# A change to a kernel

A Trainium2 kernel in Tile. Each change is traced through the code before it is run; then its result is given, and at the end why.

## The reference

~~~python
import jax, jax.numpy as jnp
from jax import lax
import numpy as np
D_MODEL = 2048
BATCH = 1
SEQ = 1024
DEPTH = 1
DEC_BATCH = 8
DEC_SEQ = 16
PAST_LEN = 1024
CHUNK = 64
Q_BLOCK = 128
HEAD_DIM = 128
SB_HEADS = 8
RET_HEADS = 8
SB_WIDTH = SB_HEADS * HEAD_DIM
RET_WIDTH = RET_HEADS * HEAD_DIM
MIX_WIDTH = SB_WIDTH + RET_WIDTH
IN_WIDTH = 4 * SB_WIDTH + 4 * RET_WIDTH
ROPE_BASE = 10000.0
EPS = 1e-6
kernel_name = "sandwich_hymba_stickbreak_retention_step"
def rms_norm(x, g):
    xf = x.astype(jnp.float32)
    y = xf * lax.rsqrt(jnp.mean(xf * xf, axis=-1, keepdims=True) + EPS)
    return (y * g.astype(jnp.float32)).astype(x.dtype)
def head_rms_norm(o, g, dtype):
    b, t, h, d = o.shape
    of = o.astype(jnp.float32)
    y = of * lax.rsqrt(jnp.mean(of * of, axis=-1, keepdims=True) + EPS)
    y = y.reshape(b, t, h * d) * g.astype(jnp.float32)
    return y.astype(dtype)
def rope(x, pos):
    half = HEAD_DIM // 2
    inv = ROPE_BASE ** (-jnp.arange(half, dtype=jnp.float32) / half)
    ang = pos.astype(jnp.float32)[:, None] * inv[None, :]
    cos = jnp.cos(ang)[None, :, None, :]
    sin = jnp.sin(ang)[None, :, None, :]
    xf = x.astype(jnp.float32)
    x1, x2 = xf[..., :half], xf[..., half:]
    out = jnp.concatenate([x1 * cos - x2 * sin, x1 * sin + x2 * cos], axis=-1)
    return out.astype(x.dtype)
def project(h, w_in, pos):
    b, t, _ = h.shape
    p = jnp.einsum('btd,de->bte', h, w_in)
    widths = [SB_WIDTH] * 4 + [RET_WIDTH] * 4
    splits = list(np.cumsum(widths)[:-1])
    q_sb, k_sb, v_sb, gate_sb, q_r, k_r, v_r, gate_r = jnp.split(p, splits, axis=-1)
    heads = lambda a, nh: a.reshape(b, t, nh, HEAD_DIM)
    q_sb, k_sb, v_sb = heads(q_sb, SB_HEADS), heads(k_sb, SB_HEADS), heads(v_sb, SB_HEADS)
    q_r = rope(heads(q_r, RET_HEADS), pos)
    k_r = rope(heads(k_r, RET_HEADS), pos) * (HEAD_DIM ** -0.5)
    v_r = heads(v_r, RET_HEADS)
    return q_sb, k_sb, v_sb, gate_sb, q_r, k_r, v_r, gate_r
def stick_breaking_block(q, k, v, q_start):
    tq, tk = q.shape[1], k.shape[1]
    z = jnp.einsum('bqhd,bkhd->bhqk', q.astype(jnp.float32), k.astype(jnp.float32)) * (HEAD_DIM ** -0.5)
    q_pos = q_start + jnp.arange(tq)
    k_pos = jnp.arange(tk)
    strict = (k_pos[None, :] < q_pos[:, None])[None, None]
    log_beta = jax.nn.log_sigmoid(z)
    log_keep = jnp.where(strict, jax.nn.log_sigmoid(-z), 0.0)
    later = lax.cumsum(log_keep, axis=3, reverse=True) - log_keep
    a = jnp.where(strict, jnp.exp(log_beta + later), 0.0)
    return jnp.einsum('bhqk,bkhd->bqhd', a.astype(v.dtype), v)
def retention_chunk(q, k, v, s, log_gamma):
    n = q.shape[1]
    idx = jnp.arange(n, dtype=jnp.float32)
    lg = log_gamma[:, None]
    decay_read = jnp.exp(lg * (idx + 1.0))
    decay_write = jnp.exp(lg * (jnp.float32(n) - 1.0 - idx))
    intra = jnp.exp(lg[:, :, None] * jnp.abs(idx[:, None] - idx[None, :]))
    qf, kf, vf = q.astype(jnp.float32), k.astype(jnp.float32), v.astype(jnp.float32)
    sf = s.astype(jnp.float32)
    scores = jnp.einsum('bihd,bjhd->bhij', qf, kf) * intra[None]
    o = jnp.einsum('bhij,bjhe->bihe', scores, vf)
    o = o + jnp.einsum('bihd,bhde->bihe', qf, sf) * decay_read.T[None, :, :, None]
    s_new = sf * jnp.exp(lg * jnp.float32(n))[None, :, :, None] + jnp.einsum('bjhd,hj,bjhe->bhde', kf, decay_write, vf)
    return o.astype(v.dtype), s_new.astype(s.dtype)
def retention_prompt(q, k, v, s0, log_gamma):
    b, t, h, d = q.shape
    nc = t // CHUNK
    to_chunks = lambda a: a.reshape(b, nc, CHUNK, h, d).transpose(1, 0, 2, 3, 4)
    def step(s, qkv):
        qc, kc, vc = qkv
        o, s = retention_chunk(qc, kc, vc, s, log_gamma)
        return s, o
    s_fin, o = lax.scan(step, s0, (to_chunks(q), to_chunks(k), to_chunks(v)))
    return o.transpose(1, 0, 2, 3, 4).reshape(b, t, h, d), s_fin
def merge(o_sb, o_r, gate_sb, gate_r, g_sb, g_r, w_out):
    y_sb = head_rms_norm(o_sb, g_sb, gate_sb.dtype) * jax.nn.silu(gate_sb)
    y_r = head_rms_norm(o_r, g_r, gate_r.dtype) * jax.nn.silu(gate_r)
    y = jnp.concatenate([y_sb, y_r], axis=-1)
    return jnp.einsum('bte,ed->btd', y, w_out)
def setup_inputs(seed: int = 0) -> dict:
    key = jax.random.key(seed)
    ks = jax.random.split(key, 11)
    f32 = jnp.float32
    nrm = jax.random.normal
    return {
        "x_prompt": nrm(ks[0], (BATCH, SEQ, D_MODEL), f32),
        "x_sample": nrm(ks[1], (DEC_BATCH, DEC_SEQ, D_MODEL), f32),
        "cache_sb_k": nrm(ks[2], (DEPTH, DEC_BATCH, PAST_LEN, SB_HEADS, HEAD_DIM), f32),
        "cache_sb_v": nrm(ks[3], (DEPTH, DEC_BATCH, PAST_LEN, SB_HEADS, HEAD_DIM), f32),
        "state_ret": nrm(ks[4], (DEPTH, DEC_BATCH, RET_HEADS, HEAD_DIM, HEAD_DIM), f32),
        "norm_pre": 1.0 + 0.05 * nrm(ks[5], (DEPTH, D_MODEL), f32),
        "w_in": nrm(ks[6], (DEPTH, D_MODEL, IN_WIDTH), f32) * (D_MODEL ** -0.5),
        "sb_head_norm": 1.0 + 0.05 * nrm(ks[7], (DEPTH, SB_WIDTH), f32),
        "ret_head_norm": 1.0 + 0.05 * nrm(ks[8], (DEPTH, RET_WIDTH), f32),
        "w_out": nrm(ks[9], (DEPTH, MIX_WIDTH, D_MODEL), f32) * (MIX_WIDTH ** -0.5),
        "norm_post": 1.0 + 0.05 * nrm(ks[10], (DEPTH, D_MODEL), f32),
    }
def reference(x_prompt, x_sample, cache_sb_k, cache_sb_v, state_ret,
              norm_pre, w_in, sb_head_norm, ret_head_norm, w_out, norm_post):
    log_gamma = jnp.log(1.0 - 2.0 ** (-5.0 - jnp.arange(RET_HEADS, dtype=jnp.float32)))
    t_p = x_prompt.shape[1]
    t_s = x_sample.shape[1]
    past = cache_sb_k.shape[2]
    pos_p = jnp.arange(t_p, dtype=jnp.int32)
    pos_s = past + jnp.arange(t_s, dtype=jnp.int32)
    xp, xs = x_prompt, x_sample
    kp_l, vp_l, sp_l, ks_l, vs_l, ss_l = [], [], [], [], [], []
    for l in range(DEPTH):
        h = rms_norm(xp, norm_pre[l])
        q_sb, k_sb, v_sb, gate_sb, q_r, k_r, v_r, gate_r = project(h, w_in[l], pos_p)
        blocks = []
        for i0 in range(0, t_p, Q_BLOCK):
            i1 = min(i0 + Q_BLOCK, t_p)
            blocks.append(stick_breaking_block(q_sb[:, i0:i1], k_sb[:, :i1], v_sb[:, :i1], i0))
        o_sb = jnp.concatenate(blocks, axis=1)
        s0 = jnp.zeros((xp.shape[0], RET_HEADS, HEAD_DIM, HEAD_DIM), state_ret.dtype)
        o_r, s_p = retention_prompt(q_r, k_r, v_r, s0, log_gamma)
        out = merge(o_sb, o_r, gate_sb, gate_r, sb_head_norm[l], ret_head_norm[l], w_out[l])
        xp = xp + rms_norm(out, norm_post[l])
        kp_l.append(k_sb)
        vp_l.append(v_sb)
        sp_l.append(s_p)
        h = rms_norm(xs, norm_pre[l])
        q_sb, k_sb, v_sb, gate_sb, q_r, k_r, v_r, gate_r = project(h, w_in[l], pos_s)
        k_all = jnp.concatenate([cache_sb_k[l].astype(k_sb.dtype), k_sb], axis=1)
        v_all = jnp.concatenate([cache_sb_v[l].astype(v_sb.dtype), v_sb], axis=1)
        o_sb = stick_breaking_block(q_sb, k_all, v_all, past)
        o_r, s_s = retention_chunk(q_r, k_r, v_r, state_ret[l], log_gamma)
        out = merge(o_sb, o_r, gate_sb, gate_r, sb_head_norm[l], ret_head_norm[l], w_out[l])
        xs = xs + rms_norm(out, norm_post[l])
        ks_l.append(k_sb)
        vs_l.append(v_sb)
        ss_l.append(s_s)
    return (xp, xs, jnp.stack(kp_l), jnp.stack(vp_l), jnp.stack(sp_l),
            jnp.stack(ks_l), jnp.stack(vs_l), jnp.stack(ss_l))
_drawn_inputs = setup_inputs
def setup_inputs(seed=0):
    import zlib
    import numpy as np
    out = dict(_drawn_inputs(seed))
    spreads = {}
    factors = {}
    for name, (base, spread) in spreads.items():
        noise = np.random.default_rng([zlib.crc32(name.encode()), seed]).standard_normal(out[name].shape)
        drawn = base * np.exp(spread * noise) if base else spread * noise
        out[name] = __import__('jax').numpy.asarray(drawn.astype(out[name].dtype))
    for name, factor in factors.items():
        out[name] = (out[name] * factor).astype(out[name].dtype)
    return out
~~~

## The kernel

This version passes the check below. Parts that the changes do not touch are left out, as marked.

~~~python
import math
from contextlib import ExitStack, nullcontext
import concourse.bass as bass
import concourse.tile as tile
from concourse import mybir
from concourse._compat import with_exitstack
from concourse.masks import make_identity
F32 = mybir.dt.float32
F32R = mybir.dt.float32r
AF = mybir.ActivationFunctionType
ALU = mybir.AluOpType
PSUM = bass.MemoryType.PSUM
DRAM = bass.MemoryType.DRAM
P = 128
D = 2048
KT = D // P
H = 8
# ... lines 18 to 20 left out
PT = 8
NT = PT + 1
SAMPLE = PT
WQ = 4
# ... lines 25 to 27 left out
PRE_CUT = 8
PRE_G = 2
D_REST = 8
# ... lines 31 to 44 left out
D_RO = (32, 30)
D_RI = (30, 30)
D_TO = (40, 40)
D_TI = (30, 34)
# ... lines 49 to 54 stand in the diff
@with_exitstack
def tile_hybrid_step(
    ctx: ExitStack,
    tc: tile.TileContext,
# ... lines 59 to 81 left out
):
    nc = tc.nc
    GROUPS = (
        dict(tiles=(0, 1, 2, 3, SAMPLE), pieces=((0, 256), (256, 384))),
        dict(tiles=(4, 5, 6, 7), pieces=((0, 512),)),
# ... lines 87 to 92 left out
    NMAX = GROUPS[0]["n"]
    xs_flat = x_sample.rearrange("b t d -> (b t) d")
    ys_flat = y_sample.rearrange("b t d -> (b t) d")
    def x_rows(t):
        return x_prompt[0, t * P : (t + 1) * P, :] if t < PT else xs_flat
    def y_rows(t):
        return y_prompt[0, t * P : (t + 1) * P, :] if t < PT else ys_flat
    const = ctx.enter_context(tc.tile_pool(name="const", bufs=1))
    scr = ctx.enter_context(tc.tile_pool(name="scr", bufs=1, space=DRAM))
    mp = ctx.enter_context(tc.tile_pool(name="mp", bufs=1))
    wp = ctx.enter_context(tc.tile_pool(name="wp", bufs=4))
    accp = ctx.enter_context(tc.tile_pool(name="accp", bufs=2, space=PSUM))
# ... lines 105 to 108 left out
    dec = const.tile([P, H, 8], F32, name="dec")
    gains = const.tile([P, 2, H], F32, name="gains")
    NB_TOK = GROUPS[1]["n"]
    s_h = scr.tile([P, KT, NB_TOK], F32, name="s_h")
    s_k = [scr.tile([P, NB_TOK], F32, name=f"s_k{h}") for h in range(H)]
    s_v = [scr.tile([P, 4, P], F32, name=f"s_v{h}") for h in range(H)]
    s_S = [scr.tile([P, P], F32, name=f"s_S{h}") for h in range(H)]
# ... lines 116 to 122 stand in the diff
        nc.scalar.activation(hi, src, AF.Copy)
        nc.vector.tensor_tensor(lo, src, hi.bitcast(F32), ALU.subtract)
    def inv_rms(pool, ssq, n, name):
        shape = list(ssq.shape)
# ... lines 127 to 129 left out
        nc.vector.tensor_scalar(v, ssq, 1.0 / n, EPS, ALU.mult, ALU.add)
        nc.scalar.activation(r, v, AF.Sqrt)
        nc.vector.reciprocal(r, r)
        nc.vector.tensor_tensor(u, r, r, ALU.mult)
        nc.vector.tensor_tensor(u, u, v, ALU.mult)
        nc.vector.tensor_scalar(u, u, -0.5, 1.5, ALU.mult, ALU.add)
        nc.vector.tensor_tensor(r, r, u, ALU.mult)
# ... lines 137 to 140 left out
    product = [None]
    AFTER = mybir.DependencyInfo(mybir.DependencyClass.NoSync, mybir.DependencyReason.DATA)
    def place(inst):
        if product[0] is not None:
            tc.add_manual_dep(inst.ins, product[0].ins.name, AFTER, reason="placed behind a product")
    class Job:
        def __init__(self, steps, after=0):
            self.steps, self.at, self.done = steps, clock[0] + after, False
            jobs.append(self)
    def tick():
        clock[0] += 1
        for job in jobs:
            if job.at <= clock[0]:
                wait = next(job.steps, None)
                jobs.remove(job)
                if wait is None:
                    job.done = True
                else:
                    job.at = clock[0] + wait
                    jobs.append(job)
                return
    def drain(job):
        while job is not None and not job.done:
            tick()
    def moving_part(pool, n, q):
        return [pool.tile([P, WQ, n], F32R, name=f"m{s}{q}", tag=f"m{s}{q}") for s in "hl"]
    def moving(pool, n):
        return [list(x) for x in zip(*(moving_part(pool, n, q) for q in range(KT // WQ)))]
    def load_block(main, k, at, src):
        q, j = divmod(k, WQ)
        for o, m, ap in src(k):
            place(nc.sync.dma_start(main[1][q][:, j, at + o : at + o + m].bitcast(F32), ap))
    def cut_part(main, q, at, n):
        for j in range(0, WQ, 2):
            hi, lo = (x[q][:, j : j + 2, at : at + n] for x in main)
            place(nc.scalar.activation(hi, lo.bitcast(F32), AF.Copy))
            nc.vector.tensor_tensor(lo, lo.bitcast(F32), hi.bitcast(F32), ALU.subtract)
    FULL = "rq rk rv rg ret q k v sg", "rq rk rg ret q k sg"
    order = {
        0: [(step, h) for h in range(H) for step in FULL[h % 2].split()],
        1: [
# ... lines 182 to 189 stand in the diff
    TOGETHER = {(0, "k", 7): ("sg",), (1, "rq", 0): ("rk", "rg", "k"), (1, "rg", 7): ("sg",)}
    REFILL = {
        0: {5: (("load", 0), ("load", 1)), 6: (("split", 0),), 7: (("split", 1),)},
        1: {2: (("load", 2),), 4: (("load", 3),), 6: (("split", 2),), 7: (("split", 3),)},
        2: {5: (("load", 0),), 6: (("load", 1),), 7: (("split", 0),)},
        3: {0: (("split", 1),), 1: (("load", 2),), 2: (("load", 3),)},
    }
    COLUMN = {"q": 0, "k": 1, "v": 2, "sg": 3, "rq": 4, "rk": 5, "rv": 6, "rg": 7}
    col = lambda i, h: i * H * P + h * P
    def column_load(name, k0, k, col, width):
        def load():
            wr = wp.tile([P, k, width], F32, name=name, tag="wr")
            rows = slice(k0 * P, (k0 + k) * P)
            last_load[0] = nc.sync.dma_start(
                wr, w_in[0, rows, col : col + width].rearrange("(k p) e -> p k e", p=P)
            )
            return wr
        return load
    def both_load(k, lo):
        def load():
            wr = wp.tile([P, 2, 2 * P], F32, name="wrx", tag="wr")
            both = w_in[0, k * P : (k + 1) * P, :].rearrange("p (c e) -> p c e", c=2)
            last_load[0] = nc.sync.dma_start(wr, both[:, :, lo : lo + 2 * P])
            return wr
        return load
    def panel_load(k, lo, width):
        def load():
            wr = wp.tile([P, width], F32, name="wr3", tag="wr")
            last_load[0] = nc.sync.dma_start(wr, w_out[0, k * P : (k + 1) * P, lo : lo + width])
# ... lines 219 to 226 stand in the diff
        if step in ("v", "rv"):
            return [column_load("wrn", 2 * w, 2, at, 2 * P) for w in range(KT // 2)]
        return [column_load("wr", w * WQ, WQ, at, P) for w in range(KT // WQ)]
    last_load = [None]
    to_load = []
    for gi in range(2):
        skip = []
        for step, h in order[gi][1 - gi :]:
            if step == "ret" or (step, h) in skip:
                continue
            group = (step,) + TOGETHER.get((gi, step, h), ())
# ... lines 238 to 245 left out
    def mixed_load(name, u, k):
        if name in "123":
            rows, c = {"1": (k, 2 * u), "2": (H + k, 2 * u), "3": (H + k, 2 * u + 1)}[name]
            return panel_load(rows, c * 512, 512)
        def load():
            wr = wp.tile([P, 512], F32, name="wrt", tag="wr")
# ... lines 252 to 257 left out
    def take_w():
        return to_load.pop(0)()
    def load_w(first=None, part=range(KT // WQ)):
        for w in part:
            wr = first[w]() if first else take_w()
            wh = wp.tile([P, WQ, P], F32R, name="wh", tag="wh")
            wl = wp.tile([P, WQ, P], F32R, name="wl", tag="wl")
            split(wh, wl, wr)
            yield w, wh, wl
    def products(mov, acc, pieces, w, wh, wl):
        hi, lo = mov
        for j in range(WQ):
            for n, (lhs, rhs) in enumerate(((wh, hi), (wh, lo), (wl, hi))):
                for a, (o, m) in zip(acc, pieces):
                    last = nc.tensor.matmul(
# ... lines 273 to 281 left out
    def acc_banks(pieces):
        return [accp.tile([P, 512], F32, name=f"acc{i}", tag=f"acc{i}") for i in range(len(pieces))]
    def project(pieces, mov):
        acc = acc_banks(pieces)
        for w, wh, wl in load_w():
# ... lines 287 to 305 left out
        run.update(after=main, load=begin, split=lambda q: cut_part(main, q, 0, n))
    def project_rows(g, mov, dst, off):
        hi, lo = mov
        nt = len(g["tiles"])
        banks = [
            accp.tile([P, 2, 2 * P], F32, name=f"accn{b}", tag=f"acc{b % 2}") for b in range((nt + 1) // 2)
        ]
        for w in range(KT // 2):
            wr = take_w()
            wh = wp.tile([P, 2, 2 * P], F32R, name="whn", tag="wh")
            wl = wp.tile([P, 2, 2 * P], F32R, name="wln", tag="wl")
# ... lines 317 to 333 left out
        for b, bank in enumerate(banks):
# ... lines 335 to 338 left out
    def project_both(mov):
        hi, lo = mov
        banks = [accp.tile([P, 512], F32, name=f"accx{t}", tag=f"acc{1 - t // 2}") for t in range(4)]
        for k in range(KT):
            wr = take_w().rearrange("p c e -> p (c e)")
            wh = wp.tile([P, 4 * P], F32R, name="whx", tag="wh")
            wl = wp.tile([P, 4 * P], F32R, name="wlx", tag="wl")
# ... lines 346 to 355 left out
    with ExitStack() as s1:
        tp = s1.enter_context(tc.tile_pool(name="tp", bufs=1))
        ep = s1.enter_context(tc.tile_pool(name="ep", bufs=1))
        def evac_split(acc, hi, lo, off=0):
# ... lines 360 to 365 left out
        def gate(acc, tag):
# ... lines 367 to 383 left out
        def first_inputs(g, mov, acc):
            rq = rope(acc, "rq", *ropes)
# ... lines 386 to 394 left out
        mov = moving(mp, NMAX)
        g0 = GROUPS[0]
        with tc.tile_pool(name="p0", bufs=2) as p0, tc.tile_pool(name="p0s", bufs=1) as p0s, tc.tile_pool(
            name="p0p", bufs=4, space=PSUM
        ) as p0p:
# ... lines 400 to 422 left out
            for c in range(PRE_G):
                cs = slice(c * D // PRE_G, (c + 1) * D // PRE_G)
                nc.sync.dma_start(gpre[:, cs], norm_pre[0, cs].partition_broadcast(P))
            loaded += [load_x(t) for t in tiles[1:3]]
            def stats(i):
# ... lines 428 to 435 left out
                for c in range(PRE_CUT):
                    cs = slice(c * D // PRE_CUT, (c + 1) * D // PRE_CUT)
# ... lines 438 to 444 left out
            for i, t in enumerate(tiles):
                if i + 1 < len(tiles):
                    scales.append(stats(i + 1))
                cs = slice(i * P, (i + 1) * P)
# ... lines 449 to 457 left out
            for w in w4:
                last = products(mov, acc[1:], g0["pieces"][1:], *w)
# ... lines 460 to 464 left out
            def stage_rest():
                for i, t in enumerate(GROUPS[1]["tiles"]):
                    hs = p0s.tile([P, KT, P], F32, name="hs", tag="hs")
# ... lines 468 to 478 left out
            job = Job(stage_rest(), D_REST)
            first = first_inputs(g0, mov, list(zip(acc, g0["pieces"])))
            drain(job)
# ... lines 482 to 488 left out
        psd = s1.enter_context(tc.tile_pool(name="psd", bufs=1, space=PSUM))
# ... lines 490 to 494 left out
        def turn_out(src, tag, q=nc.gpsimd):
# ... lines 496 to 505 left out
        def turn_in(s, raw, q=nc.sync):
# ... lines 507 to 522 left out
        def weights(kp, be, n, diag):
# ... lines 524 to 533 left out
                        compare_op=ALU.is_ge, fill=fill,
                    )
            rev = kp[:, 0:n][:, ::-1]
            nc.vector.tensor_tensor_scan(rev, rev, rev, 1.0, ALU.mult, ALU.bypass)
# ... lines 538 to 543 stand in the diff
                self.o = op.tile([P, nt, P], F32, name=tag, tag=tag, bufs=1)
                self.ssq = op.tile([P, nt], F32, name="ssq2", tag="ssq2", bufs=3)
# ... lines 546 to 552 stand in the diff
                )
                flat = self.o.rearrange("p k d -> p (k d)")
                s = turn_out(flat, f"s_o{b}_{h}_{self.nt}")
                yield D_TO[phase[0]]
                turn_in(s, flat)
                yield D_TI[phase[0]]
                while gate not in gates:
                    yield 3
                gT = gates[gate]
                n = self.nt * P
                for k in range(self.nt):
                    c = slice(k * P, (k + 1) * P)
                    blk = op.tile([P, P], F32, name="oT", tag="oT", bufs=1)
                    untangle(blk, flat[:, c])
# ... lines 567 to 573 stand in the diff
            gi = phase[0]
            kinds = "psr" if tiles[0] else "pcd"
            rows = {}
            made = []
            def scores(i, s, w):
                n = (tiles[i] + 1) * P
                if s == 0:
                    rows[i] = row_tiles(n, kinds[i % 3])
                kp, be = rows[i]
# ... lines 583 to 585 left out
                for m, (a, b) in enumerate(((0, 0), (0, 1), (1, 0))):
# ... lines 587 to 643 left out
        def decode(h, qs, rest):
# ... lines 645 to 650 left out
            def bank(name):
                return psd.tile([P, 512], F32, name=name, tag="pd")
# ... lines 653 to 668 left out
            for m in range(-KC_AHEAD, 2 * NB + 1):
                if m + KC_AHEAD < 2 * NB:
                    loaded.append(load(m + KC_AHEAD))
                if m > 0 and m % NB == 0:
                    z = bank("zc")
                    done = None
                    for j in range(2):
                        for c in (3, 0, 1, 2):
# ... lines 677 to 684 left out
                            done = done or mm
# ... lines 686 to 727 left out
            for k in range(0, 8, 2):
# ... lines 729 to 733 left out
                done = None
                for kk in (k, k + 1):
                    vc = values[kk]
                    for c in range(4):
# ... lines 738 to 743 left out
                        done = done or mm
# ... lines 745 to 758 left out
                ps = psz.tile([P, 512], F32, name="rs", tag="z")
# ... lines 760 to 841 left out
        def ret_branch(gi, g, h, ret):
            rq, rk = ret["rq"], ret["rk"]
# ... lines 844 to 846 left out
            s = turn_out(rk[:, : nt * P], f"s_rk{gi}_{h}")
            yield D_RO[phase[0]]
            raw = out.o.rearrange("p k d -> p (k d)")
            turn_in(s, raw)
            yield D_RI[phase[0]]
            n = nt * P
            untangle(rkn[:, :n], raw)
            rkn = rkn.rearrange("p (k d) -> p k d", d=P)
            if SAMPLE in g["tiles"]:
                nc.vector.tensor_scalar(rkn[:, 5, :], rkn[:, 4, :], dec[:, h, 5:6], None, ALU.mult)
                nc.vector.tensor_scalar(rkn[:, 4, :], rkn[:, 4, :], dec[:, h, 4:5], None, ALU.mult)
            nc.vector.tensor_scalar(rkn[:, :4, :], rkn[:, :4, :], dec[:, h, 1:2], None, ALU.mult)
# ... lines 859 to 865 stand in the diff
            kn = ip.tile([P, n], F32, name="kn", tag="kn") if gi else ep.tile([P, n], F32, name="kn", tag="rkn")
            nc.vector.transpose(kn[:, : 4 * P], kT)
            if ks is not None:
                nc.vector.transpose(kn[:, 4 * P :], ks)
            for i in range(4):
                q, ds = slice(32 * i, 32 * i + 32), slice(32 * i, 32 * i + 32)
# ... lines 872 to 875 left out
                if ks is not None:
# ... lines 877 to 883 left out
            out = yield from stick_breaking(tiles, h, q2, keys, rest)
            vn = rest["vn"]
            nc.scalar.dma_start(
                v_prompt[0, 0, tiles[0] * P : (tiles[0] + 4) * P, h, :].rearrange("(t p) d -> p t d", p=P),
                vn[:, off : off + 4, :],
            )
# ... lines 890 to 896 stand in the diff
            def __init__(self, gi, h, last):
                self.gi, self.h, self.last = gi, h, last
                self.rest, self.ret = {}, {}
                self.sb_job = self.ret_job = self.sg_acc = self.q2 = self.k2 = None
# ... lines 901 to 904 left out
            def rows_of(self, acc):
                return [(a, o, min(m, NB_TOK - o)) for a, (o, m) in acc]
            def drain_last(self, kind):
                if self.last:
                    drain(getattr(self.last, kind + "_job"))
                    drain({"sb": self.last.rest, "ret": self.last.ret}[kind]["end"])
            def do_rq(self):
                if (self.gi, "rq", self.h) in TOGETHER:
                    banks = [accp.tile([P, 512], F32, name="acc", tag=f"acc{i}") for i in (0, 0, 1, 1)]
                    done = self.end_rq, self.end_rk, self.end_rg, self.end_k
# ... lines 915 to 917 left out
            def end_rq(self, acc):
                if self.last:
                    drain(self.last.ret_job)
# ... lines 921 to 929 left out
            def do_rg(self):
                if (self.gi, "rg", self.h) in TOGETHER:
                    run.update(
                        load=lambda q: fill(SLOT[q], moving_part(mp, NMAX, q), 0, nc.sync),
                        split=lambda q: cut(SLOT[q]),
# ... lines 935 to 939 left out
            def end_rg(self, acc):
                self.drain_last("ret")
                self.ret["rg"] = gate(acc, "rg")
            def do_ret(self):
                if self.gi == 0 or self.h % 2 or self.h == 0:
                    self.ret["rv"] = pair["r"][:, :, self.h % 2, :]
                self.ret_job = Job(ret_branch(self.gi, self.g, self.h, self.ret), D_NAT[phase[0]])
            def do_q(self):
                nonlocal ip
                acc = project(self.pieces, mov)
                while self.last and "scored" not in self.last.rest:
                    tick()
                if (self.gi, self.h) == (1, 0):
                    drain(self.last.sb_job)
                    drain(run["dec"])
                    late.close()
# ... lines 956 to 961 stand in the diff
                    drain(run["dec"])
                    qs = kq.tile([P, P], F32, name="qs", tag="qs")
                    nc.scalar.activation(qs, acc[1][0][:, 2 * P : 3 * P], AF.Copy)
                    run["dec"] = Job(decode(self.h, qs, self.rest), D_DEC)
                if self.k2:
                    self.start_sb()
            def do_k(self):
                if (self.gi, "k", self.h) in TOGETHER:
                    replace_operand(
                        NB_TOK,
                        lambda main, q: nc.scalar.dma_start(
                            main[1][q][:, :, :NB_TOK].bitcast(F32), s_h[:, WQ * q : WQ * q + WQ, :]
                        ),
                    )
                    banks = [acc_banks(self.pieces) for _ in range(2)]
# ... lines 977 to 993 left out
                self.k2 = [kq.tile([P, NB_TOK], F32R, name=f"k{c}", tag=f"k{c}") for c in "hl"]
# ... lines 995 to 997 left out
            def start_sb(self):
# ... lines 999 to 1002 left out
                    old = [ip.tile([P, NB_TOK], F32R, name=f"kp{c}", tag=f"kold{c}") for c in "hl"]
                    split(*old, kp)
                    keys = [old, self.k2]
                last = self.last
# ... lines 1007 to 1012 left out
            def do_v(self):
                if self.last:
                    drain(self.last.sb_job)
# ... lines 1016 to 1018 left out
            def do_x(self):
                banks = project_both(mov)
                drain(self.last.sb_job)
                pair["s"] = ip.tile([P, 8, 2, P], F32, name="vn", tag="vn")
                pair["r"] = ep.tile([P, 5, 2, P], F32, name="rv", tag="rv")
                for t in (2, 3, 0, 1):
                    two = [banks[t][:, c * 2 * P : (c + 1) * 2 * P].rearrange("p (j d) -> p j d", d=P) for c in range(2)]
                    nc.scalar.activation(pair["s"][:, 4 + t], two[0], AF.Copy)
                    nc.vector.tensor_copy(pair["r"][:, t], two[1])
                self.ret["rv"] = pair["r"][:, :, 0, :]
                self.own_v()
            def own_v(self):
                vn = pair["s"][:, :, self.h % 2, :]
# ... lines 1032 to 1058 stand in the diff
                    acc = project(self.pieces, mov)
                self.drain_last("sb")
                sg = ep.tile([P, NB_TOK], F32, name="sg", tag="sg")
                for a, o, m in self.rows_of(acc):
                    gated(sg[:, o : o + m], a[:, :m])
                if self.sample:
                    drain(ends["d"])
                    gs = kq.tile([P, P], F32, name="gs", tag="gs")
                    gated(gs, acc[1][0][:, 2 * P : 3 * P])
                    self.rest["gs"] = gs
                self.rest["sg"] = sg
# ... lines 1070 to 1076 stand in the diff
                yield D_KL
# ... lines 1078 to 1083 stand in the diff
                    r = run["tq"].tile([P, 2, 2, 512], F32, name="tr", tag="tr")
                    t = run["tq"].tile([P, 4, 512], F32, name="ts", tag="ts")
                    for d in range(2):
                        rows = slice((d * H + k) * P, (d * H + k + 1) * P)
# ... lines 1088 to 1116 stand in the diff
                hi, lo = (x[:, j : j + 2, :NB_TOK] for x in mix[name])
                nc.scalar.activation(hi, lo.bitcast(F32), AF.Copy)
                nc.vector.tensor_tensor(lo, lo.bitcast(F32), hi.bitcast(F32), ALU.subtract)
        SLOT = ("a11", "a12", "S2", "S1")
        USES = {"1": "a11", "2": "a12", "6": "S2", "5": "S1", "7": "s3", "3": "s4", "4": "a22"}
        def mixed_product(name, banks, ticks, refill={}, outer=False, done=None):
            hi, lo = mix[USES[name]]
            blocks = []
            def one(k, p):
                wh, wl = blocks[k]
                ts = slice(p * P, (p + 1) * P)
                for n, (a, b) in enumerate(((hi, wh), (hi, wl), (lo, wh))):
                    product[0] = nc.tensor.matmul(
# ... lines 1130 to 1137 left out
            for k in range(H // 2):
                wr = take_w()
                for act, q in refill.get(k, ()):
                    run[act](q)
                wh = wp.tile([P, 512], F32R, name="wh3", tag="wh")
                wl = wp.tile([P, 512], F32R, name="wl3", tag="wl")
# ... lines 1144 to 1148 left out
            if outer:
                for p in range(4):
                    for k in range(H // 2):
                        one(k, p)
        for gi in range(2):
            if gi:
                mov = run["after"]
                load_rope(gi)
            phase[0] = gi
            heads = []
            for h in range(H):
                heads.append(Head(gi, h, last))
                last = heads[-1]
# ... lines 1162 to 1174 stand in the diff
            return [pool.tile([P, 512], F32, name="a3", tag=f"acc{n % 2}") for n in range(4)]
        chain = four(accp)
        mixed_product("1", chain, 1, REFILL[3])
        for kind in ("ret", "sb"):
            drain(getattr(last, kind + "_job"))
            drain({"sb": last.rest, "ret": last.ret}[kind]["end"])
        drain(run["dec"])
        drain(ends["d"])
    with ExitStack() as s3:
        c3 = s3.enter_context(tc.tile_pool(name="c3", bufs=1))
        rp = s3.enter_context(tc.tile_pool(name="rp", bufs=1))
        accq = s3.enter_context(tc.tile_pool(name="accq", bufs=2, space=PSUM))
        for name in ("s3", "a22"):
            pair3 = [c3.tile([P, H // 2, NB_TOK], F32R, name=f"{name}{c}") for c in "hl"]
            fill(name, pair3, 0, nc.gpsimd)
        gpost = c3.tile([P, D], F32, name="gpost")
# ... lines 1191 to 1197 stand in the diff
            o = outs[t][c]
            n = given[t, c] = given.get((t, c), 0) + 1
            end = n == (2 if t >= 4 and c % 2 == 0 else 4)
            if n == 1:
                nc.scalar.activation(o, bank, AF.Copy)
            elif end and t >= 4:
                nc.vector.scalar_tensor_tensor(o, bank, -1.0, o, ALU.mult, ALU.subtract)
            else:
                nc.vector.tensor_tensor(o, bank, o, ALU.add)
            if end:
# ... lines 1208 to 1218 stand in the diff
            nc.vector.tensor_reduce(v, ssq[:, 4:8, 0:2], mybir.AxisListType.X, ALU.add)
            nc.vector.tensor_tensor(w, v, ssq[:, 4:8, c], ALU.add)
            nc.vector.tensor_scalar(w, w, -4.0 / D, -4.0 * EPS, ALU.mult, ALU.add)
            return w
        def last_scale(t, c):
            v, r, u = (rp.tile([P, 1], F32, name=f"last{x}", tag=f"last{x}", bufs=2) for x in "vru")
            nc.vector.scalar_tensor_tensor(
                v, ssq[:, t, c : c + 1], -4.0 / D, rest[0][:, t - 4 : t - 3], ALU.mult, ALU.add
            )
            nc.scalar.activation(r, v, AF.Sqrt, scale=-1.0)
            nc.vector.reciprocal(r, r)
            nc.vector.scalar_tensor_tensor(u, r, r, v, ALU.mult, ALU.mult)
            nc.vector.scalar_tensor_tensor(u, u, 3.0, r, ALU.add, ALU.mult)
            return u
        def finish_first():
# ... lines 1234 to 1242 stand in the diff
            rs = inv_rms(rp, v, D, "smp")
            for c in range(4):
                cs = slice(c * 512, (c + 1) * 512)
                raw = rp.tile([P, 512], F32, name="rawc", tag="rawc")
                xr = rp.tile([P, 512], F32, name="xrc", tag="xrc")
                nc.gpsimd.dma_start(raw, s_raw[:, c, :])
                nc.gpsimd.dma_start(xr, xs_flat[:, cs])
                yield
                nc.vector.tensor_tensor(raw, raw, gpost[:, cs], ALU.mult)
                nc.vector.scalar_tensor_tensor(raw, raw, rs, xr, ALU.mult, ALU.add)
                nc.gpsimd.dma_start(ys_flat[:, cs], raw)
# ... lines 1254 to 1264 stand in the diff
                if step:
                    banks[name] = (
                        four(pools[name in "25"]) if name in "125" else banks["1" if name in "674" else "5"]
                    )
                else:
                    banks[name] = chain
                for combo in due.pop(step, ()):
                    cut(combo)
                x1, x2 = 2 * u, 2 * u + 1
                to = {"1": (0, x1), "2": (0, x1), "6": (0, x2), "3": (0, x2), "7": (4, x2), "5": (4, x2), "4": (4, x1)}
                base, c = to[name]
                def done(p):
                    give(base + p, c, banks[name][p])
# ... lines 1278 to 1295 stand in the diff
                if name == "2":
                    fill("s4", mix["a12"], half, nc.gpsimd)
                    due.setdefault(step + 2, []).append("s4")
                elif name == "3" and not final:
# ... lines 1300 to 1315 stand in the diff
    "sb_head_norm", "ret_head_norm", "w_out", "norm_post",
]
_OUTS = [
    (1, PT * P, D), (NB, DS, D), (1, 1, PT * P, H, P), (1, 1, PT * P, H, P), (1, 1, H, P, P),
    (1, NB, DS, H, P), (1, NB, DS, H, P), (1, NB, H, P, P),
]
def _constants():
# ... lines 1323 to 1325 left out
    pos = np.concatenate([np.arange(PT * P), np.tile(PAST + np.arange(DS), NB)]).astype(np.float32)
# ... lines 1327 to 1375 left out
~~~

## The check

Each version is built for the chip and then run in the instruction-level simulator with its race detector on. The run must end, and the outputs must be finite and agree with the reference within bounds. A version can fail by a data race, a semaphore race, a deadlock, NaN or inf, wrong values, a read of memory that it has not written, or a refusal by the build. The simulator fills memory that was never written with NaN and refuses most reads of bytes that still belong to an earlier tile. Tile gives a tile its slot at its first write; tiles of one tag take their slots in the order in which the code first writes them, while other ready work may be reordered; a deadlock over slots is found when the kernel is built.

## Change 1, to the kernel above

~~~diff
--- before.py
+++ after.py
@@ -49,6 +49,8 @@
 D_KL = 29
 D_LATE = 28
 D_FIN = 4
+D_SO = 18
+D_CS = 56
 EPS = 1e-6
 SCALE = 1.0 / math.sqrt(P)
 LOG_GAMMA = [math.log(1.0 - 2.0 ** (-5.0 - h)) for h in range(H)]
@@ -116,7 +118,7 @@
     s_ys = scr.tile([P, H, P], F32, name="s_ys")
     s_y = [scr.tile([P, 2 * H, g["n"]], F32, name=f"s_y{i}") for i, g in enumerate(GROUPS)]
     s_t = [scr.tile([P, H, 4, 512], F32, name=f"s_t{u}") for u in range(2)]
-    s_sum = [{n: scr.tile([P, H // 2, 512], F32, name=f"s_{n}_{q}") for n in ("S1", "S2", "s3", "s4")} for q in range(2)]
+    s_sum = {n: scr.tile([P, H, 512], F32, name=f"s_{n}") for n in ("S1", "S2", "s3", "s4")}
     s_raw = scr.tile([P, 4, 512], F32, name="s_raw")
     ssq_s = const.tile([P, 4], F32, name="ssq_s")
     def split(hi, lo, src):
@@ -182,8 +184,8 @@
             (s[:-1], int(s[-1]))
             for s in (
                 "rq0 rk0 rg0 k0 rv0 ret0 q0 v0 sg0 rq1 rk1 ret1 rg1 q1 k1 sg1 rq2 rk2 ret2 rg2 q2 k2 x2 sg2 "
-                "rq3 rk3 ret3 rg3 q3 k3 sg3 rq4 rk4 ret4 rg4 q4 k4 x4 sg4 o4 rq5 rk5 ret5 q5 k5 rg5 sg5 o5 "
-                "rq6 rk6 ret6 q6 k6 x6 sg6 rq7 q7 k7 rg6 rk7 ret7 o6 o7 rg7 sg7"
+                "rq3 rk3 ret3 rg3 q3 k3 sg3 rq4 rk4 ret4 rg4 q4 k4 x4 sg4 rq5 rk5 ret5 q5 k5 rg5 sg5 "
+                "rq6 rk6 ret6 q6 k6 x6 sg6 rq7 q7 k7 rg6 rk7 ret7 rg7 sg7"
             ).split()
         ],
     }
@@ -219,8 +221,6 @@
             return wr
         return load
     def projection_loads(step, h):
-        if step == "o":
-            return [panel_load(k, (h - 4) * 512, 512) for k in range(KT)]
         if step == "x":
             return [both_load(k, col(COLUMN["v"], h)) for k in range(KT)]
         at = col(COLUMN[step], h)
@@ -538,6 +538,7 @@
             nc.vector.tensor_tensor(be, be, kp[:, 1 : n + 1], ALU.mult)
         def acc_tile():
             return psa.tile([P, 512], F32, name="pa", tag="pa")
+        begun = set()
         class Out:
             def __init__(self, nt, tag):
                 self.nt = nt
@@ -546,7 +547,7 @@
             def done(self, i):
                 sq = op.tile([P, P], F32, name="sq", tag="sq", bufs=1)
                 nc.scalar.activation(sq, self.o[:, i, :], AF.Square, accum_out=self.ssq[:, i : i + 1])
-            def finish(self, b, h, gates, gate, dst):
+            def finish(self, b, h, gates, gate, dst, sums=0):
                 rs = inv_rms(op, self.ssq, P, "o")
                 nc.vector.tensor_tensor(
                     self.o, self.o, rs.unsqueeze(2).to_broadcast([P, self.nt, P]), ALU.mult
@@ -567,7 +568,17 @@
                     nc.vector.scalar_tensor_tensor(
                         gT[:, c], blk, gains[:, b, h : h + 1], gT[:, c], ALU.mult, ALU.mult
                     )
-                nc.gpsimd.dma_start(dst, gT[:, :n])
+                if dst is not None:
+                    nc.gpsimd.dma_start(dst, gT[:, :n])
+                if sums:
+                    while not run["rows"].done:
+                        yield 3
+                    for name in ("S1", "S2", "s4") if b else ("S1", "s3", "S2", "s4"):
+                        fresh = name == "S1" and h not in begun
+                        begun.add(h)
+                        nc.gpsimd.dma_start(
+                            s_sum[name][:, h, :], gT[:, :n], **({} if fresh else dict(accum_op=ALU.add))
+                        )
         def z_pieces(n):
             return [(s, min(512, n - s)) for s in range(0, n, 512)]
         def stick_breaking(tiles, h, q2, keys, rest):
@@ -859,7 +870,7 @@
             while "rv" not in ret:
                 yield 3
             yield from retention(gi, g, h, out, rq, rk, rkn, ret["rv"])
-            ret["end"] = Job(out.finish(1, h, ret, "rg", s_y[gi][:, H + h, :]), 2)
+            ret["end"] = Job(out.finish(1, h, ret, "rg", s_y[gi][:, H + h, :], gi), 2)
         def sb_branch(gi, tiles, h, q2, keys, kT, rest, ks):
             off = 4 * gi
             n = 4 * P if ks is None else 5 * P
@@ -890,7 +901,7 @@
             if gi == 0:
                 nc.scalar.dma_start(v_sample[0].rearrange("b t h d -> (b t) h d")[:, h, :], vn[:, 4, :])
                 nc.scalar.dma_start(s_v[h], vn[:, :4, :])
-            rest["end"] = Job(out.finish(0, h, rest, "sg", s_y[gi][:, h, : 4 * P]), 2)
+            rest["end"] = Job(out.finish(0, h, rest, "sg", None if gi else s_y[0][:, h, : 4 * P], gi), 2)
         def finished(job, end):
             return lambda: job is None or job.done and end["end"].done
         class Head:
@@ -956,6 +967,7 @@
                     ip = s1.enter_context(tc.tile_pool(name="ip2", bufs=1))
                     run["tq"] = s1.enter_context(tc.tile_pool(name="tq", bufs=1))
                     run["sums"] = Job(column_sums(), 2 * D_LATE)
+                    run["rows"] = Job(row_sums(), 2)
                 self.q2 = [kq.tile([P, NB_TOK], F32R, name=f"q{c}", tag=f"q{c}") for c in "hl"]
                 evac_split(acc, *self.q2)
                 if self.sample:
@@ -1032,27 +1044,6 @@
                 if self.gi == 1:
                     nc.sync.dma_start(vn[:, :4, :], s_v[self.h])
                 self.rest["vn"] = vn
-            def do_o(self):
-                c = self.h - 4
-                if c == 0:
-                    drain(run["ys"])
-                bank = accp.tile([P, 512], F32, name="acco", tag=f"acc{c % 2}")
-                hi, lo = mov
-                for k in range(KT):
-                    wr = take_w()
-                    wh = wp.tile([P, 512], F32R, name="who", tag="wh")
-                    wl = wp.tile([P, 512], F32R, name="wlo", tag="wl")
-                    split(wh, wl, wr)
-                    q, j = divmod(k, WQ)
-                    for n, (a, b) in enumerate(((hi, wh), (hi, wl), (lo, wh))):
-                        product[0] = nc.tensor.matmul(
-                            bank, a[q][:, j, NB_TOK:], b, start=(k == 0 and n == 0), stop=(k == KT - 1 and n == 2)
-                        )
-                        tick()
-                raw = run["tq"].tile([P, 512], F32, name="raw", tag="raw")
-                nc.scalar.activation(raw, bank, AF.Square, accum_out=ssq_s[:, c : c + 1])
-                nc.vector.tensor_copy(raw, bank)
-                nc.gpsimd.dma_start(s_raw[:, c, :], raw)
             def do_sg(self):
                 acc = self.sg_acc
                 if acc is None:
@@ -1070,7 +1061,7 @@
         run = {"dec": None}
         last = None
         mix = {}
-        def sample_rows(mov):
+        def sample_out(mov):
             for q in range(4):
                 src = s_ys[:, WQ * q : WQ * q + WQ, :] if q < 2 else s_y[0][:, WQ * q : WQ * q + WQ, NB_TOK:]
                 place(nc.sync.dma_start(mov[1][q][:, :, NB_TOK:].bitcast(F32), src))
@@ -1078,6 +1069,25 @@
             for q in range(4):
                 cut_part(mov, q, NB_TOK, P)
                 yield D_KL
+            hi, lo = mov
+            for c in range(4):
+                bank = psd.tile([P, 512], F32, name="so", tag="pd")
+                for k in range(KT):
+                    wr = panel_load(k, c * 512, 512)()
+                    wh = wp.tile([P, 512], F32R, name="who", tag="wh")
+                    wl = wp.tile([P, 512], F32R, name="wlo", tag="wl")
+                    split(wh, wl, wr)
+                    q, j = divmod(k, WQ)
+                    for n, (a, b) in enumerate(((hi, wh), (hi, wl), (lo, wh))):
+                        nc.tensor.matmul(
+                            bank, a[q][:, j, NB_TOK:], b, start=(k == 0 and n == 0), stop=(k == KT - 1 and n == 2)
+                        )
+                    yield D_SO
+                raw = run["tq"].tile([P, 512], F32, name="raw", tag="raw")
+                nc.scalar.activation(raw, bank, AF.Square, accum_out=ssq_s[:, c : c + 1])
+                nc.vector.tensor_copy(raw, bank)
+                nc.gpsimd.dma_start(s_raw[:, c, :], raw)
+                yield D_SO
         def column_sums():
             for u in range(2):
                 for k in range(H):
@@ -1088,29 +1098,30 @@
                         place(nc.sync.dma_start(
                             r[:, d], w_out[0, rows, u * 1024 : u * 1024 + 1024].rearrange("p (c e) -> p c e", c=2)
                         ))
-                    yield D_LATE
+                    yield D_CS
                     place(nc.vector.tensor_tensor(t[:, 0], r[:, 0, 0], r[:, 0, 1], ALU.subtract))
                     nc.vector.scalar_tensor_tensor(t[:, 1], t[:, 0], -1.0, r[:, 1, 1], ALU.mult, ALU.subtract)
-                    yield D_FIN
+                    yield D_CS // 7
                     place(nc.vector.tensor_tensor(t[:, 2], r[:, 1, 1], r[:, 0, 1], ALU.subtract))
                     nc.vector.scalar_tensor_tensor(t[:, 3], t[:, 1], -1.0, r[:, 1, 0], ALU.mult, ALU.subtract)
-                    yield D_FIN
+                    yield D_CS // 7
                     place(nc.gpsimd.dma_start(s_t[u][:, k], t))
-                    yield D_LATE
-        def row_sums(q):
-            h0, h1 = slice(q * H // 2, (q + 1) * H // 2), slice(H + q * H // 2, H + (q + 1) * H // 2)
-            a11, a12, a21, a22 = (s_y[g][:, hs, :NB_TOK] for g in range(2) for hs in (h0, h1))
-            s = s_sum[q]
-            for name, first, more in (("S1", a21, a22), ("s3", a11, a21), ("S2", s["S1"], a11), ("s4", s["S2"], a12)):
-                place(nc.gpsimd.dma_start(s[name], first))
-                yield D_TI[1]
-                place(nc.gpsimd.dma_start(s[name], more, accum_op=ALU.add))
+                    yield D_CS
+        def row_sums():
+            for name in ("s3", "S2", "s4"):
+                for q in range(2):
+                    hs = slice(q * H // 2, (q + 1) * H // 2)
+                    place(nc.gpsimd.dma_start(s_sum[name][:, hs, :], s_y[0][:, hs, :NB_TOK]))
+                    yield D_TI[1]
+            for q in range(2):
+                hs, hr = (slice(d * H + q * H // 2, d * H + (q + 1) * H // 2) for d in range(2))
+                place(nc.gpsimd.dma_start(s_sum["s4"][:, hs, :], s_y[0][:, hr, :NB_TOK], accum_op=ALU.add))
                 yield D_TI[1]
         def fill(name, pair, q, queue):
             h0, h1 = slice(q * H // 2, (q + 1) * H // 2), slice(H + q * H // 2, H + (q + 1) * H // 2)
             mix[name] = pair
             src = {"a11": (0, h0), "a12": (0, h1), "a22": (1, h1)}.get(name)
-            src = s_y[src[0]][:, src[1], :NB_TOK] if src else s_sum[q][name]
+            src = s_y[src[0]][:, src[1], :NB_TOK] if src else s_sum[name][:, h0, :]
             queue.dma_start(pair[1][:, :, :NB_TOK].bitcast(F32), src)
         def cut(name):
             for j in range(0, WQ, 2):
@@ -1162,13 +1173,11 @@
             if gi == 0:
                 heads[0].ret.update(zip(("rq", "rk", "rg"), first))
             for step, h in order[gi][4 - 4 * gi :]:
-                if (gi, step, h) == (1, "rq", 3):
+                if (gi, step, h) == (1, "rg", 2):
                     drain(ends["d"])
-                    run["ys"] = Job(sample_rows(mov), 2)
-                if (gi, step, h) == (1, "q", 6):
-                    run["rows"] = Job(row_sums(0), 2)
+                    run["ys"] = Job(sample_out(mov), 2)
                 if (gi, step, h) == (1, "rg", 7):
-                    drain(run["rows"])
+                    drain(run["ys"])
                     drain(run["sums"])
                 getattr(heads[h], "do_" + step)()
         def four(pool):
@@ -1191,7 +1200,6 @@
         nc.gpsimd.dma_start(gpost, norm_post[0].partition_broadcast(P))
         outs = [[rp.tile([P, 512], F32, name=f"o{t}_{c}") for c in range(4)] for t in range(PT)]
         ssq = rp.tile([P, PT, 4], F32, name="ssq3")
-        job = Job(row_sums(1), 2)
         given = {}
         xrs = {}
         def give(t, c, bank):
@@ -1208,11 +1216,23 @@
                 sq = rp.tile([P, 512], F32, name="sq3", tag="sq3")
                 nc.scalar.activation(sq, o, AF.Square, accum_out=ssq[:, t, c : c + 1])
                 nc.vector.tensor_tensor(o, o, gpost[:, c * 512 : (c + 1) * 512], ALU.mult)
-        def scale(t, c, rs, q):
+        def scale(t, c, rs):
             o = outs[t][c]
             cs = slice(c * 512, (c + 1) * 512)
-            nc.vector.scalar_tensor_tensor(o, o, rs, xrs[t][:, cs], ALU.mult, ALU.add)
-            q.dma_start(y_rows(t)[:, cs], o)
+            if added(t, c):
+                nc.scalar.activation(o, o, AF.Copy, scale=rs)
+                nc.gpsimd.dma_start(y_rows(t)[:, cs], o, accum_op=ALU.add)
+            else:
+                nc.vector.scalar_tensor_tensor(o, o, rs, xrs[t][:, c - 2, :], ALU.mult, ALU.add)
+                nc.sync.dma_start(y_rows(t)[:, cs], o)
+        def added(t, c):
+            return t < 4 or c < 2
+        def give_x():
+            for t in range(PT):
+                part = x_rows(t) if added(t, 3) else x_rows(t)[:, :1024]
+                to = y_rows(t) if added(t, 3) else y_rows(t)[:, :1024]
+                nc.gpsimd.dma_start(to, part)
+                yield 24
         def rest_of(c):
             v = rp.tile([P, 4], F32, name="most")
             w = rp.tile([P, 4], F32, name="mostw")
@@ -1234,9 +1254,11 @@
             tot = rp.tile([P, 4], F32, name="tot")
             nc.vector.tensor_reduce(tot, ssq[:, 0:4], mybir.AxisListType.X, ALU.add)
             rs = inv_rms(rp, tot, D, "out")
+            yield 2
             for t in range(4):
                 for c in range(4):
-                    scale(t, c, rs[:, t : t + 1], nc.gpsimd)
+                    scale(t, c, rs[:, t : t + 1])
+                    yield 4
         def finish_sample():
             v = rp.tile([P, 1], F32, name="sv")
             nc.vector.tensor_reduce(v, ssq_s, mybir.AxisListType.X, ALU.add)
@@ -1254,11 +1276,12 @@
                 yield
         rest = [None]
         due = {1: ["S2"], 2: ["S1"], 3: ["s3"], 4: ["a22"]}
-        ROWS_AT = {"1": (0, 0), "6": (2, 2), "5": (4, 3), "3": (6, 1)}
         step = 0
         sample = finish_sample()
         for n, (half, u, names) in enumerate(UNITS):
             final = n == 3
+            if n == 2:
+                given_x = Job(give_x(), 2)
             pools = (accp, accq) if n % 2 == 0 else (accq, accp)
             banks = {}
             for name in names:
@@ -1278,18 +1301,18 @@
                     if final and name == "4":
                         t = 4 + p
                         u_ = last_scale(t, c)
-                        for cc in range(4):
-                            scale(t, cc, u_, nc.sync)
+                        for cc in (2, 0, 3, 1):
+                            scale(t, cc, u_)
                 if step:
                     mixed_product(name, banks[name], 1, outer=final and name == "4", done=done)
                 else:
                     for p in range(4):
                         done(p)
                 if final and name == "3":
-                    finish_first()
+                    firsts = Job(finish_first(), 2)
                 if final and name == "7":
                     rest[0] = rest_of(x2)
-                if n == 1:
+                if n == 2:
                     next(sample, None)
                     next(sample, None)
                 used = USES[name]
@@ -1300,16 +1323,17 @@
                     fill("a12", mix["s4"], half if u == 0 else 1, nc.gpsimd)
                     due.setdefault(step + 2, []).append("a12")
                 elif (half, u) == (0, 1):
-                    if name == "1":
-                        drain(job)
                     fill(used, mix[used], 1, nc.gpsimd)
                     due.setdefault(step + 2, []).append(used)
-                if final and name in ROWS_AT:
-                    t, q = ROWS_AT[name]
-                    for i, s in enumerate("hl"):
-                        xr = mp.tile([P, D], F32, name="xr", tag=f"m{s}{q}")
-                        nc.gpsimd.dma_start(xr, x_rows(t + i))
-                        xrs[t + i] = xr
+                if final and name == "1":
+                    for i, tag in enumerate(("mh0", "ml0")):
+                        xr = mp.tile([P, 2, 2, 512], F32, name="xr", tag=tag)
+                        for j in range(2):
+                            t = 4 + 2 * i + j
+                            nc.gpsimd.dma_start(xr[:, j], x_rows(t)[:, 1024:].rearrange("p (c e) -> p c e", c=2))
+                            xrs[t] = xr[:, j]
+                if final and name == "6":
+                    drain(given_x)
                 step += 1
 _INS = [
     "x_prompt", "x_sample", "cache_sb_k", "cache_sb_v", "state_ret", "norm_pre", "w_in",
~~~

### Trace

1. Hunks in order.
- `D_SO = 18` and `D_CS = 56` are new tick delays.
- `s_sum` becomes four DRAM tiles [128, 8, 512].
- The `o` steps, their loads and `do_o` are removed.
- `finish` gains `begun` and `sums`: GpSimd DMAs of `gT` into `s_sum[name][:, h, :]`. The sb write to `s_y[1]` is dropped.
- `run["rows"]` now starts in `do_q` of (1, 0).
- `sample_out` runs the sample products as a job, on `psd` tag "pd", `wp` tags wr/wh/wl and `raw`.
- `row_sums` seeds s3, S2 and s4 from `s_y[0]`. `fill` indexes `[:, h0, :]`.
- The job start moves to (1, rg, 2) and its drain to (1, rg, 7).
- `scale` accumulates into `y` by DMA, and `give_x` copies x into `y`.
- `finish_first` becomes the job `firsts`, `sample` advances at n == 2, and `xr` is [128, 2, 2, 512] on mh0/ml0.

2. Are the sums unchanged? The old sums were S1 = a21+a22, s3 = a11+a21, S2 = S1+a11 and s4 = S2+a12.
- The new seeds are s3 = a11, S2 = a11 and s4 = a11+a12.
- b = 0 adds a21 to all four. b = 1 adds a22 to S1, S2 and s4.
- "S1" is first in both tuples, so `fresh` holds once per head, for the earlier branch.
- `n` = 512 in group 1 matches the slice. All four sums agree with the old ones.

3. Are the accumulations ordered? The Trainium skill, "DMA: Bandwidth & Descriptors", says that accumulation is GpSimd only and must wait for the earlier DMA's semaphore. All of these DMAs are `nc.gpsimd`. `s_sum` are pool tiles whose access history Tile tracks, and `while not run["rows"].done` traces the seeds first. `gT` is rewritten only after `drain_last`, which includes "end".

4. Does `run["rows"]` exist when (1, 0)'s ret `finish` asks for it? `ret0` precedes `q0`. The job needs `D_RO` 30 + `D_RI` 30 + 2 + `D_TO` 40 + `D_TI` 34 = 136 ticks, plus `D_NAT` and the retention. The projection in `do_q` has 16×3 = 48 matmuls before the key is set. A failure would need roughly 90 further ticks, plus those of `D_NAT` and the retention, spent in the drains of `do_q`. Those job lengths are left out.

5. Does `row_sums` read `s_y[0]` after its writes?
- Ret heads: `end_rg` of (1, 0) calls `drain_last("ret")`, so `s_y[0][:, 15]` is written.
- Sb head 7: `do_q` drains only `self.last.sb_job`, not `rest["end"]`. That end job writes `s_y[0][:, 7, :512]` about 2+40+34 = 76 ticks after `sb_job` ends. The read of heads 4 to 7 comes at tick 2+34 = 36.
- So `sb_job` has to end at least about 40 ticks before the job is created.
- Between k7 and that point lie four joint projections (192 matmuls), rv0 (8×2×4×3 = 192) and q0 (48), about 430 matmuls for a four-tile causal head.
- The length of `stick_breaking` is left out. A NaN read is possible here, and the printed lines do not show one.

6. Who reads the dropped `s_y[1][:, h]`? `fill` uses a11 and a12 from `s_y[0]` and a22 from `s_y[1][:, h1]`, which is still written. The old `row_sums` was the only printed reader.
- Half 0 of S2 and S1 is filled in `mixed_product("1", chain, 1, REFILL[3])`, after head 4's `drain_last` calls covered head 3.
- Half 1 follows the drains at rg7, sg7 and the final loop.
- The removed `drain(job)` has nothing left to guard.

7. `sample_out`, data. It starts after `drain(ends["d"])`, the same guard that covers `s_ys`, and long after `s_y[0]` is finished. Columns 512 to 639 of `mov` are loaded, then cut, then read. For k = 0, 7, 15 the pair (q, j) is (0,0), (1,3), (3,3). `start` is set only at k = 0, n = 0, on a [128, 512] fp32 tile, which is one bank. `drain(run["ys"])` comes before the rg7 refill takes the `m` tags. `to_load` stays aligned, because the steps and their loads left together and the job calls `panel_load` directly.

8. `sample_out`, slots. `wp` has 4 buffers per tag. An interrupted projection holds one wh and one wl. The job writes its pair and issues all three matmuls before `yield D_SO`, so a release never depends on a later slot. "pd" has one buffer, held for 16×18 ticks per c. Its printed user, `decode`, was drained at (1, 0). For `raw`, the Square, the copy and the DMA come in the same order as in `do_o`, and Tile serialises the two engines on the bank.

9. `give_x` against `scale`.
- t = 0 to 3 copies 2048 columns. t = 4 to 7 copies columns 0 to 1023. This matches `added`.
- For t = 5, c = 3: `xrs[5]` = `xr[:, 1]` of mh0, and index 1 holds columns 1536 to 2047, which equals `cs`. The sync DMA writes columns that `give_x` skips.
- `xr` is 8192 bytes and the tag is 4×640×4 = 10240 bytes. Slot 0 holds a11, last read by product "1".
- An activation Copy with a [128, 1] scale pointer is legal on ScalarE.
- `drain(given_x)` after "6" traces the copies before "3", since `finish_first` needs the contribution of "6" to be complete. That requires "6" to precede "3" in the final unit.
- The copy and the accumulate overlap in `y_prompt`, an output AP. Queue order does not order them, so the wait rests on Tile's per-instruction dependency tracking of that tensor.

10. Does `firsts` finish? No line drains it. Created at clock c, it steps at c+2, scales (0,0) at c+4 and scales (3,3) at c+4+15×4 = c+64. A product has 4×4×3 = 48 matmuls. "4" must follow "7", because `last_scale` needs `rest[0]` from "7".
- If "7" and "4" both follow "3" with a tick per matmul, 96 ≥ 64 and every scale is traced.
- If only "4" follows, scales 13 to 16 are lost and tile 3 of `y` keeps plain x.
- `UNITS` and the tick line are left out. The code tests "3" before "7", which fits the first order without proving it.

11. The sample generator yields twice per c, 8 yields in all, and n == 2 gives 14 `next` calls. `s_raw` and `ssq_s` are complete since rg7. `column_sums` only changes pace and is still drained. SBUF does not grow.

12. Weighing. No fault is certain from the printed lines. The open ones, in the order met, are:
- a missing key at build (step 4);
- the early read of `s_y[0][:, 7]` (step 5);
- the ordering of the accumulates on `y` (step 9);
- the undrained `firsts` (step 10).

Each depends on lines or builder behaviour that are left out. The riskiest new access is the accumulate into `y_rows(t)`, which `drain(given_x)` places after its copy in the trace. The forecast is a pass, held with moderate confidence.

Verdict before the run: it passes the check (chance of passing: 50 in 100).

### Result

The version produced NaN or inf.

~~~text
NonfiniteError: s_y0_104 has 65536 nan elements, 25%
~~~

## Trying a fix

Step 5 found it: 65536 = 128×512, one head, is 25% of the four-head read of `s_y[0]`. The seed must wait for head 7's end job, without delaying the `run["rows"]` key. Step 10's undrained `firsts` likewise trusts tick counts, so it is drained too.

~~~diff
--- before.py
+++ after.py
@@ -968,5 +968,5 @@
                     run["tq"] = s1.enter_context(tc.tile_pool(name="tq", bufs=1))
                     run["sums"] = Job(column_sums(), 2 * D_LATE)
-                    run["rows"] = Job(row_sums(), 2)
+                    run["rows"] = Job(row_sums(self.last.rest["end"]), 2)
                 self.q2 = [kq.tile([P, NB_TOK], F32R, name=f"q{c}", tag=f"q{c}") for c in "hl"]
                 evac_split(acc, *self.q2)
@@ -1108,5 +1108,7 @@
                     place(nc.gpsimd.dma_start(s_t[u][:, k], t))
                     yield D_CS
-        def row_sums():
+        def row_sums(end):
+            while not end.done:
+                yield 3
             for name in ("s3", "S2", "s4"):
                 for q in range(2):
@@ -1336,4 +1338,5 @@
                     drain(given_x)
                 step += 1
+        drain(firsts)
 _INS = [
     "x_prompt", "x_sample", "cache_sb_k", "cache_sb_v", "state_ret", "norm_pre", "w_in",
~~~

`sb_job` is drained before the job starts, so its "end" exists, and head 7's gate is already made. Every seed is then traced after the last write of `s_y[0]`, and the key appears no later than before. The wait adds no cycle or tile. The final drain is empty if `firsts` is done. The main risk is a fault that the NaN hid, most likely in the accumulates on `y` or the sample products. Chance of passing: 77 in 100.

The patched version passed the check.

The pass confirms that the end job's write has to be traced before the seeds. It did not name the head: 7 comes from reading the drains. The patched version was not run on a chip. The wait cures the read. The seeds still come from the job created in `do_q` of (1, 0), and accumulates that test `run["rows"].done` are traced after them. `drain(firsts)` was not tested alone, so neither its need nor its effect is proven.

## Why change 1 failed

The rule comes from the code. `Job` and `tick` fix the trace order, and a read traced before its write has no write to wait on. Dependency tracking can only hold the later write behind the read. A drain of `sb_job` covers the job that creates `rest["end"]`, not that follow-up job.

In the passing kernel, head 7 was read by `row_sums(1)`, started in the last phase, long after the `drain_last("sb")` in `do_sg`. On a chip the seed would likely copy stale DRAM bytes into `s3` and corrupt the output (not run).

The trace in hindsight. Step 5 found the place: "`do_q` drains only `self.last.sb_job`, not `rest["end"]`", with 76 against 36 ticks. It rightly required `sb_job` to end about 40 ticks before the new job is created, but then offered "about 430 matmuls" as margin, assuming a tick per matmul, with no line that meets the requirement. It also left out the ticks of `drain(run["dec"])`.

The printed `while self.last and "scored" not in self.last.rest` and `drain(self.last.sb_job)` allow for that job still running in `do_q`. `drain_last` shows that "end" needs its own drain.

Step 12 went wrong by forecasting a pass with no line closing this read, and by calling the accumulate into `y_rows(t)` the riskiest access. An early unguarded read of NaN-filled DRAM pointed to a failure by NaN.

The lines behind steps 4 and 9 stand unchanged in the patched version, apart from a longer wait on `run["rows"]`, and it builds and passes. Step 10 stays open for the version before the patch, since the patched version drains `firsts`.

To carry over. When a change starts a trace-time job earlier, check for each region it reads and another job writes that something in the code puts the write first in the trace, such as a drain or a `done` test that covers the writing job. Follow-up jobs such as `rest["end"]` count as writing jobs of their own. A tick margin that rests on job lengths not worked out leaves the read open.
